# A change to a kernel

A Trainium2 kernel in raw Bass. Each change is traced through the code before it is run; then its result is given, and at the end why.

## The inputs

From the reference program:

~~~python
D_MODEL = 2048
BATCH = 1
SEQ = 256
DEPTH = 4
N_MIXERS = 4
N_SSD = (DEPTH + 3) // 4
N_FOX = (DEPTH + 2) // 4
N_MLA = (DEPTH + 1) // 4
N_S5 = DEPTH // 4
ALPHA = (2.0 * DEPTH) ** 0.25
BETA = (8.0 * DEPTH) ** -0.25
LN_EPS = 1e-5
RMS_EPS = 1e-6
Q_BLOCK = 128
SSD_EXPAND = 2
SSD_D_INNER = SSD_EXPAND * D_MODEL
SSD_HEADDIM = 64
SSD_HEADS = SSD_D_INNER // SSD_HEADDIM
SSD_GROUPS = 8
SSD_STATE = 128
SSD_CONV = 4
SSD_CHUNK = 128
SSD_CONV_DIM = SSD_D_INNER + 2 * SSD_GROUPS * SSD_STATE
SSD_IN_DIM = SSD_D_INNER + SSD_CONV_DIM + SSD_HEADS
DT_PROJ_SCALE = 0.1
FOX_HEADS = 16
FOX_HEAD_DIM = D_MODEL // FOX_HEADS
FOX_WIDTH = FOX_HEADS * FOX_HEAD_DIM
FOX_IN_DIM = 4 * FOX_WIDTH + FOX_HEADS
FGATE_PROJ_SCALE = 0.1
MLA_HEADS = 16
MLA_Q_RANK = 512
MLA_KV_RANK = 512
MLA_NOPE = 128
MLA_ROPE = 64
MLA_V = 128
MLA_WIDTH = MLA_HEADS * MLA_V
MLA_IN_DIM = MLA_Q_RANK + MLA_KV_RANK + MLA_ROPE + MLA_WIDTH
ROPE_BASE = 10000.0
S5_WIDTH = D_MODEL
S5_GROUP = 16
def setup_inputs(seed=0):
    out = dict(first_inputs(seed))
    for name, value in second_inputs(seed + 1).items():
        if name != "x":
            out[name + "_2"] = value
    return out
def setup_inputs(seed=0):
    import zlib
    import numpy as np
    out = dict(_drawn_inputs(seed))
    spreads = {}
    factors = {'ssd_conv_b': 5.59,
     'ssd_norm_w': 8.0,
     'mla_q_norm': 8.0,
     'mla_kv_norm': 8.0,
     's5_lambda_re': 64.0,
     's5_lambda_im': 64.0,
     's5_log_step': 64.0,
     's5_b_re': 64.0,
     's5_b_im': 64.0,
     's5_c_re': 64.0,
     's5_c_im': 64.0,
     's5_d': 6.666,
     's5_w_glu': 2.892,
     's5_b_glu': 8.0,
     'g_mix_2': 3.149,
     'diff_lambda_2': 4.531,
     'diff_subln_2': 5.566,
     'g_cross_2': 8.0,
     'g_mem_2': 8.0,
     'g_ffn_2': 4.094,
     'conv_b_2': 28.654,
     'g_final_2': 7.703}
    for name, (base, spread) in spreads.items():
        noise = np.random.default_rng([zlib.crc32(name.encode()), seed]).standard_normal(out[name].shape)
        drawn = base * np.exp(spread * noise) if base else spread * noise
        out[name] = jnp.asarray(drawn.astype(out[name].dtype))
    for name, factor in factors.items():
        out[name] = (out[name] * factor).astype(out[name].dtype)
    return out
~~~

## The kernel

This version passes the check below. Parts that the changes do not touch are left out, as marked.

~~~python
from contextlib import ExitStack
import numpy as np
import concourse.bass as bass
from concourse import mybir
F32 = mybir.dt.float32
F32R = mybir.dt.float32r
I32 = mybir.dt.int32
ACT = mybir.ActivationFunctionType
ALU = mybir.AluOpType
AX = mybir.AxisListType
P = 128
T = 256
TT = T // P
D = 2048
KC = D // P
N = 512
SLOT = 4 * N
RING = 6
PARTS = 4
LEAD = 3
ALPHA = 8.0 ** 0.25
LN_EPS, RMS_EPS = 1e-5, 1e-6
NEG = -1e30
TWO_PI = 2 * np.pi
SSD_GROUPS, SSD_HEADS, SSD_INNER = 8, 64, 4096
E8 = SSD_HEADS // SSD_GROUPS
FOX_HEADS = MLA_HEADS = MIX_HEADS = 16
DFF = 5632
# ... lines 29 to 35 left out
FFN_SLOT = CROSS_SLOT + 8
SLOTS = FFN_SLOT + 11 * 12
def weight_stream(w):
    stream = np.zeros((SLOTS, P, SLOT), np.float32)
    at = [0]
    def put(*pieces):
        column = 0
        for m, r, k, c, n in pieces:
# ... lines 44 to 46 left out
            view = stream[at[0], :, :kc * whole].reshape(P, kc, whole)
# ... lines 48 to 153 left out
C_ID, C_TRI, C_TRIQ, C_ONES = 0, 128, 256, 384
# ... lines 155 to 181 left out
    add = np.zeros((16, 512), np.float32)
# ... lines 183 to 191 left out
    con, hot, add = shape_constants()
# ... lines 193 to 224 left out
class At:
    def __init__(self, first, step=0, it=None):
        self.first, self.step, self.it = first, step, it
    def plus(self, k):
        return At(self.first + k, self.step, self.it)
    def over(self, k):
        assert self.step % k == 0
        return At(self.first // k, self.step // k, self.it)
    def times(self, k):
        return At(self.first * k, self.step * k, self.it)
    def value(self):
        return self.first if self.it is None else self.it * self.step + self.first
def wait(engine, sem, at, k=0):
    at = at.plus(k) if isinstance(at, At) else At(at + k)
    if at.it is not None:
        assert at.step + at.first > 0
        engine.wait_ge(sem, at.value())
    elif at.first > 0:
        engine.wait_ge(sem, at.first)
class Claims:
    def __init__(self):
        self.used, self.local, self.step, self.it = [0, 0], [0, 0], (0, 0), None
    def loop(self, it, step, start=1):
        self.it, self.step, self.local, self.start = it, step, [0, 0], start
    def end(self, iterations):
        assert self.local == list(self.step), self.local
        self.used = [u + iterations * s for u, s in zip(self.used, self.step)]
        self.loop(None, (0, 0))
# ... lines 253 to 261 left out
def program(nc, a, keep):
    def sb(name, shape, dt=F32, within=keep):
        return within.enter_context(nc.sbuf_tensor(name, shape, dt))
    def sem(name):
        return keep.enter_context(nc.semaphore(name))
    acc = sb("acc", [P, TT, D])
    XH = sb("XH", [P, KC, T], F32R)
    XL = sb("XL", [P, KC, T], F32R)
# ... lines 270 to 273 left out
    gain = sb("gain", [P, D])
# ... lines 275 to 283 left out
    YH = sb("YH", [P, 4, T], F32R)
    YL = sb("YL", [P, 4, T], F32R)
    stats = sb("stats", [P, TT, 4, 6])
    mstats = sb("mstats", [P, TT, 4, 6])
    mv = sb("mv", [P, TT, 2])
    powin = sb("powin", [P, 4])
    powout = sb("powout", [P, 4])
    fcol = sb("fcol", [16, 1])
    small = sb("small", [P, KC, 64])
    ident = con[:, C_ID:C_ID + P]
# ... lines 294 to 298 left out
    with ExitStack() as s:
        src = sb("src", [P, TT, D], within=s)
# ... lines 301 to 410 left out
    with ExitStack() as s:
        natg = sb("natg", [P, TT, N], within=s)
        natu = sb("natu", [P, TT, N], within=s)
        gc = sb("gc", [P, 4, T], within=s)
        tg = sb("tg", [P, 4, T], within=s)
        hh = sb("hh", [P, 4, T], within=s)
        fw = sb("fw", [P, 4, 44], within=s)
        fwg = sb("fwg", [P, 4, 4], within=s)
    banks = keep.enter_context(nc.psum_tensor("banks", [P, 8, N], F32))
    bank = [banks[:, i, :] for i in range(8)]
# ... lines 421 to 429 left out
    slots_used = sem("slots_used")
    free = [sem("pair0_free"), sem("pair1_free")]
# ... lines 432 to 435 left out
    src_ready = sem("src_ready")
# ... lines 437 to 440 left out
    pow_asked = sem("pow_asked")
    pow_done = sem("pow_done")
# ... lines 443 to 462 left out
    out_stored = sem("out_stored")
# ... lines 464 to 540 left out
    unat2_ready = sem("unat2_ready")
    gT_done = sem("gT_done")
    gconv_ready = sem("gconv_ready")
    gtanh_ready = sem("gtanh_ready")
    uT2_done = sem("uT2_done")
    hidden_ready = sem("hidden_ready")
    fh_ready = sem("fh_ready")
    fl_ready = sem("fl_ready")
# ... lines 549 to 562 left out
    cpT_ready = sem("cpT_ready")
    cpv_done = sem("cpv_done")
    co_nat = sem("co_nat")
    coT_done = sem("coT_done")
# ... lines 567 to 572 stand in the diff
            return SLOT // 2
        r = n.first + n.step - MIX_SLOT
        if not 0 <= r < CROSS_SLOT - MIX_SLOT:
            return SLOT
        return 4 * 384 if r < 8 or (r - 8) % 12 < 8 else 2 * N
    EARLY = {x + LEAD for x in (FOX_SLOT, MLA_SLOT, S5_SLOT, MIX_SLOT, CROSS_SLOT, FFN_SLOT)}
    def split_high(act, n, early=False):
        if n.it is None and (n.first >= SLOTS or (n.first in EARLY and not early)):
            return
        wait(act, raw_loaded[n.first % RING], n.over(RING).times(16), 16)
        wait(act, slots_used, n, 1 - PARTS)
        at = slice(0, slot_width(n))
        nc.scalar.activation(WH[:, n.first % PARTS, at], raw[:, n.first % RING, at], ACT.Copy).then_inc(hi_ready, 1)
    def split_low(dve, n, early=False):
        if n.it is None and (n.first >= SLOTS or (n.first in EARLY and not early)):
            return
        wait(dve, hi_ready, n, 1)
        at = slice(0, slot_width(n))
        nc.vector.tensor_tensor(WL[:, n.first % RING, at], raw[:, n.first % RING, at],
                                WH[:, n.first % PARTS, at].bitcast(F32), ALU.subtract).then_inc(lo_ready, 1)
    def first_lows(pool, slot, r):
        pool.wait_ge(src_ready, 4 * (r - 1) + 2)
# ... lines 595 to 605 left out
    def products(pe, n, chunks, width, pair, first, last, xh=XH, xl=XL, k0=0, cols=None, done=True, only=None,
                 tts=range(TT)):
        wait(pe, lo_ready, n, 1)
        place, low = n.first % PARTS, n.first % RING
        wh = WH[:, place, 0:chunks * width].rearrange("p (k n) -> p k n", k=chunks)
        wl = WL[:, low, 0:chunks * width].rearrange("p (k n) -> p k n", k=chunks)
        lo, hi = cols or (0, width)
        for k in only or range(chunks):
            for tt in tts:
                out = pairs[pair][tt][:, lo:hi]
                at = slice(tt * P, tt * P + P)
                start, stop = first and k == 0, last and k == chunks - 1
                nc.tensor.matmul(out, xh[:, k0 + k, at], wh[:, k, lo:hi], start=start, stop=False)
                nc.tensor.matmul(out, xh[:, k0 + k, at], wl[:, k, lo:hi], start=False, stop=False)
                ins = nc.tensor.matmul(out, xl[:, k0 + k, at], wh[:, k, lo:hi], start=False, stop=stop)
        if done:
            ins.then_inc(slots_used, 1)
        return ins
    def products_across(pe, n, pair, s, ks=range(4)):
        wait(pe, lo_ready, n, 1)
        place, low = n.first % PARTS, n.first % RING
# ... lines 627 to 636 left out
        if ks[-1] == 3:
            ins.then_inc(slots_used, 1)
    def out_products_of(pe, claims, n, c, pair, chunks=4, first=0):
        wait(pe, free[pair], claims.claim(pair))
        products(pe, n.plus(c), chunks, N, pair, True, True, YH, YL, k0=first)
    def begin_half(pe, claims, slot, chunks, begun, c, upto):
        if begun[c] == 0 and c % 2 == 0:
            wait(pe, free[c // 2], claims.claim(c // 2))
        half_products(pe, At(slot + c), chunks, bank[c][:, :], 0, range(begun[c], upto))
        begun[c] = upto
    def last_products(pe, claims, slot, i, source, chunks=4, begun=(0, 0, 0, 0), turn_second=None, beside=None):
        for tt in range(TT):
            for c in range(4):
                if beside is not None:
                    beside(tt, c)
                if turn_second is not None and (tt, c) == (0, 2):
                    turn_second()
                if turn_second is not None and (tt, c) == (1, 0):
                    pe.wait_ge(yl_ready, SSD_GROUPS + 1)
                if c % 2 == 0 and (tt or not begun[c]):
                    wait(pe, free[c // 2], claims.claim(c // 2))
                rest = range(0 if tt else begun[c], chunks)
                half_products(pe, At(slot + c), chunks, bank[c][:, :], tt, rest).then_inc(slots_used if tt else half_done, 1)
                if tt == 1 and c == 2 and i is not None:
                    turn_groups(pe, i, source, 0, 2)
        if i is not None:
            turn_groups(pe, i, source, 2, 4)
    def half_products(pe, n, chunks, out, tt, ks):
        wait(pe, lo_ready, n, 1)
        place, low = n.first % PARTS, n.first % RING
        wh = WH[:, place, 0:chunks * N].rearrange("p (k n) -> p k n", k=chunks)
        wl = WL[:, low, 0:chunks * N].rearrange("p (k n) -> p k n", k=chunks)
        at = slice(tt * P, tt * P + P)
# ... lines 670 to 674 left out
    def first_products(pe, claims, n, width, pair, i, source, ends=True):
        wait(pe, free[pair], claims.claim(pair))
# ... lines 677 to 685 left out
        products(pe, n.plus(2), 4, width, pair, False, False, k0=8)
# ... lines 687 to 689 left out
    def add_half(dve, slot, tt, c):
        if tt == 0:
            half_count[0] += 1
            dve.wait_ge(half_done, half_count[0])
        else:
            dve.wait_ge(slots_used, slot + c + 1)
        at = acc[:, tt, c * N:c * N + N]
        ins = nc.vector.tensor_tensor(at, at, bank[c][:, :], ALU.add)
        if c % 2:
            ins.then_inc(free[c // 2], 1)
        dve.drain()
        nc.vector.bn_stats(stats[:, tt, c, :], at)
    half_count = [0]
    def add_out(dve, n, c, pair):
        wait(dve, slots_used, n, c + 1)
        for tt in range(TT):
            at = acc[:, tt, c * N:c * N + N]
            ins = nc.vector.tensor_tensor(at, at, pairs[pair][tt][:, :], ALU.add)
        ins.then_inc(free[pair], 1)
    def evacuate(act, dst, pair, n, width=N):
        wait(act, slots_used, n, 1)
        for tt in range(TT):
            ins = nc.scalar.activation(dst[:, tt, 0:width], pairs[pair][tt][:, 0:width], ACT.Copy)
        ins.then_inc(free[pair], 1)
    asked = {"act": 0, "pe": 0, "pow": 0}
    served_pe, served_act, served_pool = [0], [0], [0]
    def ask(kind):
        asked[kind] += 1
        return asked[kind]
    def narrow_products(pe, n, out):
        wait(pe, lo_ready, n, 1)
        place, low = n.first % PARTS, n.first % RING
# ... lines 722 to 727 left out
        ins.then_inc(slots_used, 1)
# ... lines 729 to 731 left out
    def turn_groups(pe, i, source, lo, hi):
        for q in range(lo, hi):
# ... lines 734 to 737 left out
            else:
                pe.wait_ge(src_ready, 4 * turn_after[i] + 2 * tt + c // 8 + 1)
# ... lines 740 to 744 left out
    def turn_high(act, i, lo=0, hi=8):
        for q in range(lo, hi):
            tt, c = q // 4, 4 * (q % 4)
            if i == 5:
                act.wait_ge(slots_used, CKV_SLOT + 2 * (q % 4) + 2)
            act.wait_ge(xt_done, 8 * i + q + 1)
            nc.scalar.activation(XH[:, c:c + 4, tt * P:tt * P + P],
                                 bank[4 + q % 4][:, :].rearrange("p (k t) -> p k t", k=4), ACT.Copy).then_inc(xh_ready, 1)
    def turn_low(dve, i, lo=0, hi=8):
        for q in range(lo, hi):
# ... lines 755 to 757 left out
            nc.vector.tensor_tensor(XL[at], bank[4 + q % 4][:, :].rearrange("p (k t) -> p k t", k=4),
                                    XH[at].bitcast(F32), ALU.subtract).then_inc(xl_ready, 1)
    def scale_residual(dve):
        for tt in range(TT):
# ... lines 762 to 767 left out
        for tt in range(TT):
            nc.vector.bn_stats(stats[:, tt, c, :], source[:, tt, c * N:c * N + N])
    def last_out(dve, slot, i, norm, begun=False, low_second=None, beside=None):
        if not begun:
            split_low(dve, At(slot + LEAD))
        for c in range(4):
            if beside is not None:
                beside(c)
            add_half(dve, slot, 0, c)
            if low_second is not None and c == 1:
                low_second()
        norm(dve, 0)
        for c in range(3):
            add_half(dve, slot, 1, c)
        if i is not None:
            turn_low(dve, i, 0, 2)
        add_half(dve, slot, 1, 3)
        norm(dve, 1)
        if i is not None:
            turn_low(dve, i, 2, 6)
            dve.wait_ge(lo_ready, slot + 3 + LEAD)
            split_low(dve, At(slot + 3 + LEAD))
            turn_low(dve, i, 6, 7)
            split_low(dve, At(slot + 4 + LEAD), True)
            turn_low(dve, i, 7, 8)
# ... lines 793 to 806 left out
    def aggregate(dve, tt, of=stats):
        dve.drain()
        nc.vector.bn_aggr(mv[:, tt, :], of[:, tt, :, :].rearrange("p c s -> p (c s)"))
        dve.drain()
    def layer_norm(r):
        def norm(dve, tt):
            aggregate(dve, tt)
            nc.vector.tensor_scalar(powin[:, tt:tt + 1], mv[:, tt, 1:2], LN_EPS, None, ALU.add).then_inc(pow_asked, 1)
# ... lines 815 to 820 left out
            dve.wait_ge(pow_done, ask("pow"))
            for at in halves:
                nc.vector.scalar_tensor_tensor(acc[:, tt, at], acc[:, tt, at], powout[:, tt:tt + 1], offs[:, at],
                                               ALU.mult, ALU.add).then_inc(src_ready, 1)
# ... lines 825 to 827 left out
    def rms_norm(r, source, target):
        def norm(dve, tt, of=stats):
            aggregate(dve, tt, of)
            one = slice(tt, tt + 1)
            nc.vector.tensor_tensor(powin[:, one], mv[:, tt, 0:1], mv[:, tt, 0:1], ALU.mult)
            dve.drain()
            nc.vector.scalar_tensor_tensor(powin[:, one], powin[:, one], RMS_EPS, mv[:, tt, 1:2], ALU.add,
                                           ALU.add).then_inc(pow_asked, 1)
            dve.wait_ge(norm_loaded, norm_count[r])
            dve.wait_ge(pow_done, ask("pow"))
            for t, at in HALVES:
                if t == tt:
                    nc.vector.scalar_tensor_tensor(rows_of(target, tt, at), rows_of(source, tt, at), powout[:, one],
                                                   gain[:, at], ALU.mult, ALU.mult).then_inc(src_ready, 1)
        return norm
    def power(pool, count, lo=0, hi=TT):
        wait(pool, pow_asked, count)
        nc.gpsimd.tensor_tensor(powout[:, lo:hi], powin[:, lo:hi], con[:, C_NHALF:C_NHALF + hi - lo],
                                ALU.pow).then_inc(pow_done, 1)
    def norm_powers(pool, slot=None, r=None):
        for tt in range(TT):
# ... lines 849 to 858 left out
    def load_norm(pool, r):
        if r > 1:
            pool.wait_ge(src_ready, 4 * (r - 1))
        pool.dma_start(gain[:, :], a["gains"][r - 1, :].partition_broadcast(P)).then_inc(norm_loaded, 16)
        if r in LAYER_NORMS:
            pool.dma_start(offs[:, :], a["ln_b"][LAYER_NORMS.index(r), :].partition_broadcast(P)).then_inc(norm_loaded, 16)
    def ssd_tensor(pe, claims):
# ... lines 866 to 872 left out
        def turn_out(g):
            wait(pe, normed, g, 1)
            for k in range(4):
                for tt in range(TT):
                    ins = nc.tensor.transpose(bank[6 + k // 2][:, (k % 2) * T + tt * P:(k % 2) * T + tt * P + P],
                                              yn[:, tt, k * P:k * P + P], ident)
            ins.then_inc(yt_done, 1)
        def turn_half(g, tt):
            wait(pe, normed, g, 1 + tt)
            for k in range(4):
                ins = nc.tensor.transpose(bank[6 + k // 2][:, (k % 2) * T + tt * P:(k % 2) * T + tt * P + P],
                                          yn[:, tt, k * P:k * P + P], ident)
            ins.then_inc(yt_done, 1)
        def diagonal(g, c):
            wait(pe, m_ready, g.times(4), 2 * c + 2)
            wait(pe, xdt_ready, g, 1)
            if c == 1:
                wait(pe, state_ready, g, 1)
            for e in range(E8):
                ins = nc.tensor.matmul(bank[4 + c][:, e * 64:e * 64 + 64], em[:, c, e, :],
                                       xdt[:, c, e * 64:e * 64 + 64], start=True, stop=True)
            ins.then_inc(ydiag_done, 1)
        def group(g, n, first, last):
            if not first:
                turn_out(g.plus(-1))
            wait(pe, free[1], claims.claim(1))
            for s in range(4):
                products(pe, n.plus(s), 4, N, 1, s == 0, s == 3, k0=4 * s)
            if first:
                turn_rows()
            wait(pe, free[0], claims.claim(0))
            products(pe, n.plus(4), 4, N, 0, True, False)
            wait(pe, nat_ready, g.times(2), 1)
            wait(pe, y_read, g.times(3))
            if first:
# ... lines 908 to 910 left out
            for k in range(6):
                for tt in range(TT):
                    source = natx[:, tt, k * P:k * P + P] if k < 4 else natbc[:, tt, (k - 4) * P:(k - 3) * P]
                    ins = nc.tensor.transpose(bank[4 + k // 2][:, (k % 2) * T + tt * P:(k % 2) * T + tt * P + P],
                                              source, ident)
# ... lines 916 to 922 left out
            nc.tensor.transpose(bank[6][:, 0:P], xc[:, 4, 0:P], ident).then_inc(back_done, 1)
# ... lines 924 to 928 left out
            if first:
                wait(pe, free[1], claims.claim(1))
# ... lines 931 to 938 left out
            if first:
                products(pe, o.plus(3), 4, 256, 1, False, True, k0=12)
            else:
                out_products_of(pe, claims, o, 3, 0)
            if last:
# ... lines 944 to 947 left out
            if not first and not last:
                wait(pe, free[0], claims.claim(0))
                for s in range(4):
                    products(pe, n.plus(12 + s), 4, 256, 0, s == 0, s == 3, k0=4 * s)
        first_products(pe, claims, At(0), 256, 0, 0, acc)
        narrow_products(pe, At(4), bank[7][:, 0:T])
        group(At(0), At(5), True, False)
        with pe.Fori(0, (SSD_GROUPS - 2) // 3) as it:
            claims.loop(it, (12, 9), 0)
            for i in range(1, 4):
                group(At(i, 3, it), At(1 + 16 * i, 48, it), False, False)
            claims.end((SSD_GROUPS - 2) // 3)
        group(At(SSD_GROUPS - 1), At(1 + 16 * (SSD_GROUPS - 1)), False, True)
        pe.wait_ge(yl_ready, SSD_GROUPS)
        last_products(pe, claims, FOX_SLOT - 4, 1, acc, turn_second=lambda: turn_half(At(SSD_GROUPS - 1), 1))
    def ssd_scalar(act):
        def time_steps_one():
            act.wait_ge(dt_asked, 1)
            nc.scalar.activation(t2, t2, ACT.Exp, scale=-1.0)
# ... lines 967 to 969 left out
        def time_steps_two():
            act.wait_ge(dt_asked, 2)
            nc.scalar.activation(eaT[:, 0:P], acsT[:, 0:P], ACT.Exp, scale=-1.0, bias=acsT[:, P - 1:P])
            nc.scalar.activation(eaT[:, P:T], acsT[:, P:T], ACT.Exp)
            act.drain().then_inc(dt_rows, 1)
        def high_out(g):
            wait(act, yt_done, g, 1)
            for k in range(4):
                ins = nc.scalar.activation(YH[:, k, :], bank[6 + k // 2][:, (k % 2) * T:(k % 2) * T + T], ACT.Copy,
                                           scale=nwg(g, k))
            ins.then_inc(yh_ready, 1)
        def high_half(g, tt):
            wait(act, yt_done, g, 1 + tt)
            for k in range(4):
                lo = (k % 2) * T + tt * P
                ins = nc.scalar.activation(YH[:, k, tt * P:tt * P + P], bank[6 + k // 2][:, lo:lo + P], ACT.Copy,
                                           scale=nwg(g, k))
            ins.then_inc(yh_ready, 1)
        def square_half(g, tt):
            wait(act, gated, g, 1 + tt)
            nc.scalar.activation(tz[:, tt, :], yn[:, tt, :], ACT.Square, accum_out=ss[:, tt:tt + 1])
            act.drain().then_inc(squared, 1)
        def exps(g, k):
            wait(act, seg_ready, g.times(4), k + 1)
            nc.scalar.activation(decay[:, k % 2, :, :], decay[:, k % 2, :, :], ACT.Exp).then_inc(decay_ready, 1)
        def group(g, n, first, last):
            if not first:
                high_out(g.plus(-1))
            for s in range(3 if first else 4):
                split_high(act, n.plus(s + LEAD))
            wait(act, gated, g)
            evacuate(act, natx, 1, n.plus(3))
            act.drain().then_inc(nat_ready, 1)
            if first:
                split_high(act, n.plus(3 + LEAD))
            for s in range(4, 6):
                split_high(act, n.plus(s + LEAD))
            wait(act, conv_ready, g, 1)
            wait(act, ydiag_done, g.times(2))
            nc.scalar.activation(em[:, :, :, :].rearrange("p c e t -> p (c e t)")[:, 0:6 * T],
                                 xc[:, :, :].rearrange("p k t -> p (k t)"), ACT.Tanh, scale=0.5).then_inc(tanh_ready, 1)
# ... lines 1011 to 1013 left out
            nc.scalar.activation(bnat[:, :], bank[6][:, 0:P], ACT.Copy).then_inc(bnat_ready, 1)
# ... lines 1015 to 1020 left out
            nc.scalar.activation(tz[:, :, :], natz[:, :, :], ACT.Tanh, scale=0.5).then_inc(nat_ready, 1)
# ... lines 1022 to 1029 left out
            nc.scalar.activation(state[:, :], bank[5][:, :], ACT.Copy, scale=0.25).then_inc(state_ready, 1)
# ... lines 1031 to 1070 left out
    def ssd_vector(dve):
        dve.wait_ge(params_loaded, 16 * 5)
        nc.vector.tensor_scalar(hrow[:, :], hrow[:, :], 0.5, None, ALU.mult)
        def time_steps(n):
            wait(dve, slots_used, n, 1)
# ... lines 1076 to 1113 left out
        def low_out(g):
            wait(dve, yh_ready, g, 1)
            for k in range(4):
                ins = nc.vector.scalar_tensor_tensor(
                    YL[:, k, :], bank[6 + k // 2][:, (k % 2) * T:(k % 2) * T + T], nwg(g, k),
                    YH[:, k, :].bitcast(F32), ALU.mult, ALU.subtract)
            ins.then_inc(yl_ready, 1)
        def low_half(g, tt):
            wait(dve, yh_ready, g, 1 + tt)
            for k in range(4):
                lo = (k % 2) * T + tt * P
                ins = nc.vector.scalar_tensor_tensor(
                    YL[:, k, tt * P:tt * P + P], bank[6 + k // 2][:, lo:lo + P], nwg(g, k),
                    YH[:, k, tt * P:tt * P + P].bitcast(F32), ALU.mult, ALU.subtract)
            ins.then_inc(yl_ready, 1)
# ... lines 1129 to 1132 left out
        def ask_power(g, tt):
            wait(dve, squared, g, 1 + tt)
            nc.vector.tensor_scalar(powin[:, tt:tt + 1], ss[:, tt:tt + 1], 1.0 / (4 * N), RMS_EPS, ALU.mult,
                                    ALU.add).then_inc(pow_asked, 1)
        def norm_half(g, tt):
            wait(dve, pow_done, g, 1 + tt)
# ... lines 1139 to 1160 left out
        def seg(g, k):
# ... lines 1162 to 1165 left out
            for e in range(4):
                h = 4 * half + e
                ins = nc.vector.tensor_scalar(decay[:, k % 2, e, :], arow[:, h, c * P:c * P + P],
                                              acsg[:, c, h:h + 1], 0.0, ALU.subtract, ALU.min)
            ins.then_inc(seg_ready, 1)
        def weighted(g, k):
            c, half = k // 2, k % 2
            wait(dve, decay_ready, g.times(4), k + 1)
            nc.vector.tensor_tensor(em[:, c, 4 * half:4 * half + 4, :], decay[:, k % 2, :, :],
                                    cbm[:, c:c + 1, :].to_broadcast([P, 4, P]), ALU.mult).then_inc(m_ready, 1)
        def group(g, n, first, last):
            if not first:
                low_out(g.plus(-1))
            if g.it is None:
                xs = slice(4 * g.first, 4 * g.first + 4)
                bc = slice(32 + g.first, 48, 8)
                nc.vector.tensor_copy(cwg[:, :, 4:6], cw[:, :, bc])
            else:
                xs = bass.ds(g.times(4).value(), 4)
                for j in range(2):
                    nc.vector.tensor_copy(cwg[:, :, 4 + j:5 + j], cw[:, :, bass.ds(g.plus(32 + 8 * j).value(), 1)])
            nc.vector.tensor_copy(cwg[:, :, 0:4], cw[:, :, xs])
            if not first:
                for c in range(TT):
                    nc.vector.tensor_copy(acsg[:, c, :], heads(acs[:, c, :], g))
            for s in range(2):
                split_low(dve, n.plus(s + LEAD))
            if first:
                time_columns()
                for c in range(TT):
                    nc.vector.tensor_copy(acsg[:, c, :], heads(acs[:, c, :], g))
            for s in range(2, 3 if first else 4):
                split_low(dve, n.plus(s + LEAD))
            if first:
# ... lines 1200 to 1286 left out
            nc.vector.tensor_scalar(powin[:, 0:TT], ss[:, :], 1.0 / (4 * N), RMS_EPS, ALU.mult,
                                    ALU.add).then_inc(pow_asked, 1)
            wait(dve, pow_done, g, 1)
# ... lines 1290 to 1326 left out
        for tt in range(TT):
# ... lines 1328 to 1333 left out
    SCALE = {"fox": 128.0 ** -0.5, "mla": 192.0 ** -0.5, "diff": 64.0 ** -0.5, "flat": 128.0 ** -0.5}
# ... lines 1335 to 1343 left out
        for j, at in enumerate((0, K_AT[kind])):
# ... lines 1345 to 1383 left out
        for tt in range(TT):
            ins = nc.tensor.transpose(bank[7][:, T + tt * P:T + tt * P + P], yh[:, tt, :], ident)
        ins.then_inc(headT_done, 1)
    def head_to_sbuf(act, m, p, pair, n, kind):
        wait(act, slots_used, n, 1)
        wait(act, head_ready, m, -1)
        for tt in range(TT):
            ins = nc.scalar.activation(nat[:, p, tt, 0:WIDTH[kind]], pairs[pair][tt][:, 0:WIDTH[kind]], ACT.Copy)
        ins.then_inc(free[pair], 1)
        act.drain()
        if kind == "fox":
            nc.scalar.activation(tzh[:, p, :, :], nat[:, p, :, 384:512], ACT.Tanh, scale=0.5).then_inc(head_nat, 1)
# ... lines 1396 to 1405 left out
    def head_high(act, m, place, kind):
        wait(act, headT_done, m, 1)
        nc.scalar.activation(YH[:, place, :], bank[7][:, T:2 * T], ACT.Copy,
                             scale=subg[:, 0:1] if kind == "diff" else HEAD_SCALE[kind]).then_inc(headh_ready, 1)
    HEAD_SCALE = {"fox": 0.5, "mla": 0.5, "flat": 1.0}
# ... lines 1411 to 1470 left out
        for tt in range(TT):
# ... lines 1472 to 1489 left out
        for tt in range(TT):
# ... lines 1491 to 1497 left out
    def fox_tensor(pe, claims):
# ... lines 1499 to 1508 left out
        def body(m, n, first):
# ... lines 1510 to 1544 left out
    def last_heads_tensor(pe, claims, m, kind, slot, i, source, chunks=4, begun=None):
# ... lines 1546 to 1583 left out
    def fox_scalar(act):
# ... lines 1585 to 1590 left out
        def body(m, n, first):
            o = 0
            for h in range(4):
                p = h % 2
                before, two = not (first and h == 0), not (first and h < 2)
                for s in range(4):
                    split_high(act, n.plus(4 * h + s + o + LEAD))
                    if s == 0 and two:
                        head_high(act, m.plus(h - 2), (h - 2) % 4, "fox")
                    if s == 1 and before:
                        exponentials(act, m.plus(h - 1), "fox")
                head_to_sbuf(act, m.plus(h), p, p, n.plus(4 * h + 3 + o), "fox")
                if h == 0 and first:
                    split_high(act, n.plus(4 + LEAD))
                    forget_gates()
                    o = 1
                if h == 1 and not first:
                    o = 4
                    for c in range(4):
                        split_high(act, n.plus(8 + c + LEAD))
# ... lines 1611 to 1614 left out
    def fox_vector(dve):
# ... lines 1616 to 1644 left out
        def body(m, n, first):
# ... lines 1646 to 1681 left out
    def mla_tensor(pe, claims):
# ... lines 1683 to 1691 left out
        for tt in range(TT):
# ... lines 1693 to 1706 left out
        for tt in range(TT):
# ... lines 1708 to 1735 left out
        def body(m, n):
# ... lines 1737 to 1790 left out
    def mla_scalar(act):
# ... lines 1792 to 1835 left out
        def body(m, n):
# ... lines 1837 to 1882 left out
    def mla_vector(dve):
# ... lines 1884 to 1888 left out
        for tt in range(TT):
# ... lines 1890 to 1966 left out
        def body(m, n, b):
# ... lines 1968 to 2130 left out
    def s5_scalar(act):
# ... lines 2132 to 2144 left out
        def stack(b, cols, parts):
            lo, hi = cols
            view = banks[:, 2 * (b % 2):2 * (b % 2) + 2, :].rearrange("p b (c k s) -> p (b c) k s", c=2, s=4)
# ... lines 2148 to 2157 left out
        def direct(c):
            act.wait_ge(direct_done, c + 1)
            view = bank[4][0:32, :].rearrange("p (j w) -> p j w", j=4)
# ... lines 2161 to 2164 left out
        def unstack(c, parts):
            act.wait_ge(y5_done, c + 1)
            view = uy5[:, c, :].rearrange("p (k s) -> p k s", s=4)
# ... lines 2168 to 2239 left out
        def glu(j, pair, last):
            nc.scalar.activation(tz5[:, :, :], z5[:, 4 * j:4 * j + 4, :], ACT.Tanh, scale=0.5).then_inc(ztanh_ready, 1)
            act.wait_ge(slots_used, n + last + 1)
            view = banks[:, 2 * pair:2 * pair + 2, :].rearrange("p b (c t) -> p (b c) t", t=T)
# ... lines 2244 to 2565 left out
        for tt in range(TT):
# ... lines 2567 to 2574 left out
    def memory_pool(pool):
        rows = a["mem"].rearrange("(t p) d -> p t d", p=P)
        pool.wait_ge(state_made, CHUNKS5)
        for tt in range(TT):
# ... lines 2579 to 2595 left out
        pool.wait_ge(slots_used, S5_SLOT + 54)
# ... lines 2597 to 2607 left out
        for i in range(4):
            if i:
                pool.wait_ge(slots_used, CKV_SLOT - 4 + i)
# ... lines 2611 to 2617 left out
        for i in range(5, 8):
            pool.wait_ge(slots_used, CKV_SLOT - 2 + i)
# ... lines 2620 to 2622 left out
    def mix_tensor(pe, claims):
        def body(m, n, kind, before, first):
            for h in range(2):
# ... lines 2626 to 2628 left out
                wait(pe, free[h], claims.claim(h))
                one, two = not (first and h == 0), not first
                was = kind if h else before
                for s in range(4):
                    for part in ((0, 1), (2, 3)) if s == 0 else (range(4),):
                        products(pe, n.plus(4 * h + s), 4, 384, h, s == 0, s == 3, k0=4 * s, done=part[-1] == 3,
                                 only=part)
# ... lines 2636 to 2649 left out
        def loop(lo, hi, kind):
            with pe.Fori(lo, hi) as it:
                claims.loop(it, (3, 3), lo)
                body(At(MIX_HEAD, 2, it), At(MIX_SLOT - 4, 12, it), kind, kind, False)
                claims.end(hi - lo)
# ... lines 2655 to 2659 left out
    def mix_scalar(act):
        def body(m, n, kind, before, first):
            for h in range(2):
                was = kind if h else before
                for s in range(4):
                    split_high(act, n.plus(4 * h + s + LEAD))
                    if s == 1 and not (first and h == 0):
                        exponentials(act, m.plus(h - 1), was)
                    if s == 1 and not first:
                        head_high(act, m.plus(h - 2), h, before)
                head_to_sbuf(act, m.plus(h), h, h, n.plus(4 * h + 3), kind)
            if not first:
                for c in range(4):
                    split_high(act, n.plus(8 + c + LEAD))
# ... lines 2674 to 2680 left out
    def mix_vector(dve):
        def body(m, n, kind, before, first):
# ... lines 2683 to 2726 left out
    def cross_tensor(pe, claims):
# ... lines 2728 to 2768 left out
        first_products(pe, claims, n, N, 0, 6, src, ends=False)
        products(pe, n.plus(3), 4, N, 0, False, True, k0=12, tts=(0,), done=False).then_inc(cq_half, 1)
        products(pe, n.plus(3), 4, N, 0, False, True, k0=12, tts=(1,), done=False, only=(0, 1))
        turn_query(0)
        products(pe, n.plus(3), 4, N, 0, False, True, k0=12, tts=(1,), only=(2, 3))
# ... lines 2774 to 2787 left out
    def cross_scalar(act):
# ... lines 2789 to 2793 left out
        act.wait_ge(slots_used, CROSS_SLOT + 4)
        nc.scalar.activation(nat[:, 0, 1, :], bank[1][:, :], ACT.Copy).then_inc(free[0], 1)
        act.drain().then_inc(cq_nat, 1)
        for tt in range(TT):
            for b in range(2):
                act.wait_ge(cmax_ready, 2 * tt + b + 1)
                for x in range(2):
                    h = 2 * b + x
                    nc.scalar.activation(cprob[:, h, tt, :], score_bank(tt, b)[:, x * T:x * T + T], ACT.Exp,
                                         scale=SCALE["flat"], bias=cmax[:, h, tt:tt + 1], accum_out=csum[:, h, tt:tt + 1])
                act.drain().then_inc(cprob_ready, 1)
        act.wait_ge(coT_done, 1)
        nc.scalar.activation(YH[:, :, 0:P], column_bank(0).rearrange("p (h t) -> p h t", h=4), ACT.Copy).then_inc(coh_ready, 1)
# ... lines 2807 to 2809 left out
        nc.scalar.activation(YH[:, :, P:T], column_bank(1).rearrange("p (h t) -> p h t", h=4), ACT.Copy).then_inc(coh_ready, 1)
        last_splits(act, CROSS_SLOT + 4, 7, True)
    def cross_vector(dve):
# ... lines 2813 to 2831 left out
        def scaled(tt):
# ... lines 2833 to 2836 left out
        def low_columns(tt):
            dve.wait_ge(coh_ready, tt + 1)
            at = slice(tt * P, tt * P + P)
            nc.vector.tensor_tensor(YL[:, :, at], column_bank(tt).rearrange("p (h t) -> p h t", h=4),
                                    YH[:, :, at].bitcast(F32), ALU.subtract).then_inc(col_ready, 1)
# ... lines 2842 to 2866 left out
        last_out(dve, CROSS_SLOT + 4, 7, rms_norm(8, acc, src), True, beside=second_half)
    FF_BLOCKS = DFF // N
    def ffn_tensor(pe, claims):
        def turn_block(source, b):
            for k in range(4):
                for tt in range(TT):
                    ins = nc.tensor.transpose(bank[b + k // 2][:, (k % 2) * T + tt * P:(k % 2) * T + tt * P + P],
                                              source[:, tt, k * P:k * P + P], ident)
            return ins
# ... lines 2876 to 2882 stand in the diff
                wait(pe, free[0], claims.claim(0))
                for s in range(4):
                    products(pe, n.plus(s), 4, N, 0, s == 0, s == 3, k0=4 * s)
                    if s == 0:
                        turn_up(i.plus(-1))
            u = n.plus(4)
            if not first:
                wait(pe, fl_ready, i)
                out_products_of(pe, claims, n.plus(4), 0, 1)
                u = n.plus(8)
            else:
                wait(pe, free[1], claims.claim(1))
                products(pe, u, 4, N, 1, True, False)
            wait(pe, gnat_ready, i, 1)
            wait(pe, gconv_ready, i)
            turn_block(natg, 4).then_inc(gT_done, 1)
            if not first:
                for c in range(1, 4):
# ... lines 2901 to 2921 stand in the diff
                    high(i.plus(-1))
            wait(act, gT_done, i)
            evacuate(act, natg, 0, n.plus(3))
            act.drain().then_inc(gnat_ready, 1)
            u = n.plus(4) if first else n.plus(8)
            if not first:
                for s in range(4, 8):
                    split_high(act, n.plus(s + LEAD))
            split_high(act, u.plus(LEAD))
            wait(act, gconv_ready, i, 1)
            nc.scalar.activation(tg[:, :, :], gc[:, :, :], ACT.Tanh, scale=0.5).then_inc(gtanh_ready, 1)
# ... lines 2933 to 2945 stand in the diff
            wait(dve, uT2_done, i, 1)
            for b in range(2):
                nc.vector.scalar_tensor_tensor(hh[:, 2 * b:2 * b + 2, :],
                                               bank[6 + b][:, :].rearrange("p (k t) -> p k t", k=2), 0.5,
                                               gc[:, 2 * b:2 * b + 2, :], ALU.mult, ALU.mult)
            dve.drain().then_inc(hidden_ready, 1)
# ... lines 2952 to 2957 stand in the diff
            at = slice(0, 4) if at.it is None else bass.ds(at.value(), 4)
            nc.vector.tensor_copy(fwg[:, :, :], fw[:, :, at])
            for s in range(4):
                split_low(dve, n.plus(s + LEAD))
                if s == 0 and not first:
                    hidden(i.plus(-1))
                if s == 1 and not first:
                    low(i.plus(-1))
# ... lines 2966 to 2972 left out
            for j in range(3):
                for k in range(4):
# ... lines 2975 to 2977 left out
                    else:
                        nc.vector.scalar_tensor_tensor(gc[:, k, j:T], b[:, 0:T - j], fwg[:, 2 - j, k:k + 1],
                                                       gc[:, k, j:T], ALU.mult, ALU.add)
                if j < 2:
                    dve.drain()
            dve.drain().then_inc(gconv_ready, 1)
# ... lines 2984 to 2986 left out
                    add_out(dve, n.plus(4), c, 1 - c % 2)
                split_low(dve, u.plus(LEAD))
            wait(dve, gtanh_ready, i, 1)
            nc.vector.scalar_tensor_tensor(gc[:, :, :], tg[:, :, :], 1.0, gc[:, :, :], ALU.add, ALU.mult)
# ... lines 2991 to 3002 stand in the diff
        def load_x(tt):
            sp.dma_start(acc[:, tt, :], a["x"][tt * P:tt * P + P, :]).then_inc(x_loaded[tt], 16)
        def load(n):
            width = slot_width(n)
            if n.it is not None or n.first >= RING:
                wait(sp, slots_used, n, 1 - RING)
            source = a["stream"][n.first:n.first + 1] if n.it is None else a["stream"][bass.ds(n.value(), 1)]
            sp.dma_start(raw[:, n.first % RING, 0:width],
# ... lines 3011 to 3014 left out
        def load_run(first, period, count):
            with sp.Fori(0, count) as it:
# ... lines 3017 to 3022 left out
        load_run(17, 48, (SSD_GROUPS - 2) // 3)
        load_each(113, 119)
        load_run(119, 12, 18)
        load_each(335, MIX_SLOT + 8)
# ... lines 3027 to 3036 stand in the diff
        pool.wait_ge(x_loaded[1], 16)
        pool.dma_start(con[:, C_TRI:CONSTS], a["con"][:, C_TRI:CONSTS]).then_inc(params_loaded, 16)
        pool.dma_start(hrow[:, :], a["ssd_rows"].rearrange("o h -> (o h)").partition_broadcast(P)).then_inc(params_loaded, 16)
        pool.dma_start(hcol[:, :], a["ssd_cols"]).then_inc(params_loaded, 16)
# ... lines 3041 to 3125 left out
        claims = Claims()
# ... lines 3127 to 3140 left out
    ins = {f"in_{k}": np.ascontiguousarray(v) for k, v in data.items()}
# ... lines 3142 to 3147 left out
~~~

## The check

Each version is built for the chip and then run in the instruction-level simulator with its race detector on. The run must end, and the outputs must be finite and agree with the reference within bounds. A version can fail by a data race, a semaphore race, a deadlock, NaN or inf, wrong values, a read of memory that it has not written, or a refusal by the build. The simulator fills memory that was never written with NaN and refuses most reads of bytes that still belong to an earlier tile.

## Change 1, to the kernel above

~~~diff
--- before.py
+++ after.py
@@ -567,6 +567,9 @@
     coh_ready = sem("coh_ready")
     col_ready = sem("col_ready")
     fw_loaded = sem("fw_loaded")
+    up_half = sem("up_half")
+    gained = sem("gained")
+    scaled = sem("scaled")
     def slot_width(n):
         i = n.first + n.step * (n.it is not None)
         if i < 4 or i < FOX_SLOT - 16 and (i - 1) % 16 >= 12:
@@ -2876,7 +2879,13 @@
         def turn_up(i):
             wait(pe, unat2_ready, i, 1)
             turn_block(natu, 6).then_inc(uT2_done, 1)
-        def body(i, n, first):
+        def turn_up_half(tt):
+            pe.wait_ge(unat2_ready, FF_BLOCKS + tt)
+            for k in range(4):
+                ins = nc.tensor.transpose(bank[6 + k // 2][:, (k % 2) * T + tt * P:(k % 2) * T + tt * P + P],
+                                          natu[:, tt, k * P:k * P + P], ident)
+            ins.then_inc(uT2_done, 1)
+        def body(i, n, first, last=False):
             if first:
                 first_products(pe, claims, n, N, 0, 7, src)
             else:
@@ -2901,21 +2910,33 @@
                     out_products_of(pe, claims, n.plus(4), c, 1 - c % 2)
                 wait(pe, free[1], claims.claim(1))
                 products(pe, u, 4, N, 1, True, False)
-            for s in range(1, 4):
+            for s in range(1, 3 if last else 4):
                 products(pe, u.plus(s), 4, N, 1, False, s == 3, k0=4 * s)
+            if last:
+                products(pe, u.plus(3), 4, N, 1, False, True, k0=12, tts=(0,), done=False).then_inc(up_half, 1)
+                products(pe, u.plus(3), 4, N, 1, False, True, k0=12, tts=(1,), only=(0, 1), done=False)
+                turn_up_half(0)
+                products(pe, u.plus(3), 4, N, 1, False, True, k0=12, tts=(1,), only=(2, 3))
+                turn_up_half(1)
         body(At(0), At(FFN_SLOT), True)
-        with pe.Fori(1, FF_BLOCKS) as it:
+        with pe.Fori(1, FF_BLOCKS - 1) as it:
             claims.loop(it, (3, 3))
             body(At(0, 1, it), At(FFN_SLOT - 4, 12, it), False)
-            claims.end(FF_BLOCKS - 1)
-        turn_up(At(FF_BLOCKS - 1))
-        pe.wait_ge(fl_ready, FF_BLOCKS)
-        last_products(pe, claims, SLOTS - 4, None, None)
+            claims.end(FF_BLOCKS - 2)
+        body(At(FF_BLOCKS - 1), At(SLOTS - 16), False, True)
+        def half_hidden(tt, c):
+            if c == 0:
+                pe.wait_ge(fl_ready, FF_BLOCKS + tt)
+        last_products(pe, claims, SLOTS - 4, None, None, beside=half_hidden)
     def ffn_scalar(act):
         def high(i):
             wait(act, hidden_ready, i, 1)
             nc.scalar.activation(YH[:, :, :], hh[:, :, :], ACT.Copy).then_inc(fh_ready, 1)
-        def body(i, n, first):
+        def high_half(tt):
+            act.wait_ge(hidden_ready, FF_BLOCKS + tt)
+            at = slice(tt * P, tt * P + P)
+            nc.scalar.activation(YH[:, :, at], hh[:, :, at], ACT.Copy).then_inc(fh_ready, 1)
+        def body(i, n, first, last=False):
             for s in range(4):
                 split_high(act, n.plus(s + LEAD))
                 if s == 1 and not first:
@@ -2933,13 +2954,25 @@
             for s in range(1, 4):
                 split_high(act, u.plus(s + LEAD))
             wait(act, uT2_done, i)
-            evacuate(act, natu, 1, u.plus(3))
+            if last:
+                act.wait_ge(up_half, 1)
+                nc.scalar.activation(natu[:, 0, :], bank[2][:, :], ACT.Copy)
+                act.drain().then_inc(unat2_ready, 1)
+                wait(act, slots_used, u, 4)
+                nc.scalar.activation(natu[:, 1, :], bank[3][:, :], ACT.Copy).then_inc(free[1], 1)
+            else:
+                evacuate(act, natu, 1, u.plus(3))
             act.drain().then_inc(unat2_ready, 1)
         body(At(0), At(FFN_SLOT), True)
-        with act.Fori(1, FF_BLOCKS) as it:
+        with act.Fori(1, FF_BLOCKS - 1) as it:
             body(At(0, 1, it), At(FFN_SLOT - 4, 12, it), False)
-        high(At(FF_BLOCKS - 1))
+        body(At(FF_BLOCKS - 1), At(SLOTS - 16), False, True)
+        high_half(0)
+        high_half(1)
         last_splits(act, SLOTS - 4, None)
+        act.wait_ge(pow_done, served_pool[0])
+        act.wait_ge(gained, 1)
+        nc.scalar.activation(src[:, 1, D // 2:D], src[:, 1, D // 2:D], ACT.Copy, scale=powout[:, 1:2]).then_inc(scaled, 1)
     def ffn_vector(dve):
         dve.wait_ge(fw_loaded, 16)
         def hidden(i):
@@ -2952,6 +2985,36 @@
         def low(i):
             wait(dve, fh_ready, i, 1)
             nc.vector.tensor_tensor(YL[:, :, :], hh[:, :, :], YH[:, :, :].bitcast(F32), ALU.subtract).then_inc(fl_ready, 1)
+        def hidden_half(tt):
+            dve.wait_ge(uT2_done, FF_BLOCKS + tt)
+            for b in range(2):
+                view = bank[6 + b][:, :].rearrange("p (k t) -> p k t", k=2)
+                at = slice(tt * P, tt * P + P)
+                nc.vector.scalar_tensor_tensor(hh[:, 2 * b:2 * b + 2, at], view[:, :, at], 0.5,
+                                               gc[:, 2 * b:2 * b + 2, at], ALU.mult, ALU.mult)
+            dve.drain().then_inc(hidden_ready, 1)
+        def low_half(tt):
+            dve.wait_ge(fh_ready, FF_BLOCKS + tt)
+            at = slice(tt * P, tt * P + P)
+            nc.vector.tensor_tensor(YL[:, :, at], hh[:, :, at], YH[:, :, at].bitcast(F32), ALU.subtract).then_inc(fl_ready, 1)
+        def times_gain(c):
+            at = slice(c * N, c * N + N)
+            return nc.vector.tensor_tensor(src[:, 1, at], acc[:, 1, at], gain[:, at], ALU.mult)
+        def last_half():
+            for c in range(3):
+                add_half(dve, SLOTS - 4, 1, c)
+                times_gain(c)
+            add_half(dve, SLOTS - 4, 1, 3)
+            aggregate(dve, 1)
+            nc.vector.tensor_tensor(powin[:, 1:2], mv[:, 1, 0:1], mv[:, 1, 0:1], ALU.mult)
+            dve.drain()
+            nc.vector.scalar_tensor_tensor(powin[:, 1:2], powin[:, 1:2], RMS_EPS, mv[:, 1, 1:2], ALU.add,
+                                           ALU.add).then_inc(pow_asked, 1)
+            times_gain(3).then_inc(gained, 1)
+            dve.drain()
+            dve.wait_ge(pow_done, ask("pow"))
+            nc.vector.tensor_scalar(src[:, 1, 0:D // 2], src[:, 1, 0:D // 2], powout[:, 1:2], None,
+                                    ALU.mult).then_inc(src_ready, 1)
         def body(i, n, first):
             dve.drain()
             at = i.times(4)
@@ -2991,12 +3054,19 @@
             for s in range(1, 4):
                 split_low(dve, u.plus(s + LEAD))
         body(At(0), At(FFN_SLOT), True)
-        with dve.Fori(1, FF_BLOCKS) as it:
+        with dve.Fori(1, FF_BLOCKS - 1) as it:
             body(At(0, 1, it), At(FFN_SLOT - 4, 12, it), False)
+        body(At(FF_BLOCKS - 1), At(SLOTS - 16), False)
         dve.drain()
-        hidden(At(FF_BLOCKS - 1))
-        low(At(FF_BLOCKS - 1))
-        last_out(dve, SLOTS - 4, None, rms_norm(9, acc, src))
+        hidden_half(0)
+        low_half(0)
+        hidden_half(1)
+        low_half(1)
+        split_low(dve, At(SLOTS - 1))
+        for c in range(4):
+            add_half(dve, SLOTS - 4, 0, c)
+        rms_norm(9, acc, src)(dve, 0)
+        last_half()
     block = keep.enter_context(nc.Block())
     @block.sync
     def _(sp):
@@ -3027,10 +3097,13 @@
         load_run(MIX_SLOT + 8, 12, MIX_HEADS // 2 - 1)
         load_each(CROSS_SLOT - 4, FFN_SLOT)
         load_run(FFN_SLOT, 12, 11)
-        for tt in range(TT):
-            sp.wait_ge(src_ready, 32 + 2 * tt + 2)
-            sp.dma_start(a["y"][tt * P:tt * P + P, :], src[:, tt, :]).then_inc(out_stored, 16)
-        sp.wait_ge(out_stored, 32)
+        sp.wait_ge(src_ready, 34)
+        sp.dma_start(a["y"][0:P, :], src[:, 0, :]).then_inc(out_stored, 16)
+        sp.wait_ge(src_ready, 35)
+        sp.dma_start(a["y"][P:T, 0:D // 2], src[:, 1, 0:D // 2]).then_inc(out_stored, 16)
+        sp.wait_ge(scaled, 1)
+        sp.dma_start(a["y"][P:T, D // 2:D], src[:, 1, D // 2:D]).then_inc(out_stored, 16)
+        sp.wait_ge(out_stored, 48)
     @block.gpsimd
     def _(pool):
         pool.dma_start(ident, a["con"][:, C_ID:C_ID + P]).then_inc(ident_loaded, 16)
~~~

### Trace

1. Hunks in order.
- Three semaphores: `up_half`, `gained`, `scaled`.
- PE: `turn_up_half` (banks 6 and 7, `natu`, `uT2_done`). The last up product is split by row half. The loop becomes `Fori(1, FF_BLOCKS - 1)`, followed by a peeled `body(At(FF_BLOCKS - 1), At(SLOTS - 16), False, True)`. `last_products` gets waits on `fl_ready`.
- Act: `high_half` (`hh` to `YH`), evacuation of banks 2 and 3 in halves, the peeled body, and a final scaling of `src[:, 1, D // 2:D]`.
- DVE: `hidden_half`, `low_half`, `times_gain`, `last_half`, and the peeled body `body(At(FF_BLOCKS - 1), At(SLOTS - 16), False)`.
- SP: three stores, with a final wait for 48.

2. Slot arithmetic. FF_BLOCKS = 5632/512 = 11, and SLOTS = FFN_SLOT + 132. The loop's n is FFN_SLOT - 4 + 12i: i=1 gives FFN_SLOT + 8, i=5 gives FFN_SLOT + 56, and i=9 gives FFN_SLOT + 104. The peeled i=10 needs FFN_SLOT + 116 = SLOTS - 16, as written. The up slots are SLOTS-8 to SLOTS-5, and the out products start at SLOTS-4. `claims.end(FF_BLOCKS - 2)` is 9 trips, matching `Fori(1, 10)`.

3. Could the half handshakes deadlock? Whole blocks 0 to 9 leave `unat2_ready`, `uT2_done`, `hidden_ready`, `fh_ready` and `fl_ready` at 10. The peeled PE body performs `turn_up(i.plus(-1))` for block 9 inside that count. The halves then wait for 11 and 12 and produce 11 and 12 in each.
Act must first finish `split_high(u.plus(3 + LEAD))`, slot SLOTS-2, which waits for `slots_used` >= SLOTS-5. That value arrives when slot SLOTS-6 is finished, before the split product, so Act can reach `act.wait_ge(up_half, 1)`. The second half waits for SLOTS-4, and PE's `only=(2, 3)` product gives it before `turn_up_half(1)` waits. There is no cycle.

4. Accumulation in the split product. Slots u to u+2 go to pair 1 whole. On u+3, tt=0 runs k 0 to 3 and increments `up_half` on its last matmul. tt=1 runs k 0,1 and then 2,3, with `stop` at k=3 and no `start`. Act reads bank 2 while PE writes bank 3, which are different banks. `free[1]` is incremented once, on the bank 3 read, after the drained bank 2 read. The count stays at one per claim.

5. Banks 6 and 7 across the halves. After `turn_up_half(0)`, DVE runs `hidden_half(0)`, reading columns 0:128 and 256:384 of each bank. PE goes on to `turn_up_half(1)`, writing the other columns of the same banks. Its wait is `unat2_ready` >= 12, which Act gives from `slots_used` alone. Neither that wait nor `lo_ready` depends on `hidden_ready` reaching 11.
The Trainium skill's PSUM page says that a PE write and a VectorE read of one bank and quadrant collide even at disjoint columns. The SSD path first holds PE at `pe.wait_ge(yl_ready, SSD_GROUPS)` before its second turn; nothing comparable stands here. In time, six N=512 matmuls and an Act evacuation of 512 columns separate the two, against two DVE reads of 256 elements. An overlap is possible, though not likely, and a detector that goes by order at bank granularity would report it. This stays open as a possible B.

6. `YH`, `YL` and `hh`. Block 9's readers on PE finish before `uT2_done` 11, since the matmuls complete in order. `high_half(1)` writes columns 128:256 while PE reads 0:128 for tt=0. PE takes `fl_ready` >= 12 at (1, 0). That is ordered.

7. The peeled DVE body with i = At(10) and `it` None. What in the body tests for a loop iterator? The lines are `at = i.times(4)`, then `at = slice(0, 4) if at.it is None else bass.ds(at.value(), 4)`, then `nc.vector.tensor_copy(fwg[:, :, :], fw[:, :, at])`.
For block 0, `it` is None and 0:4 is right. For trip i=1, `ds(4, 4)`; for i=9, `ds(36, 4)`. For the peeled block, `i.times(4)` is At(40) with `it` None, so the slice is 0:4 rather than 40:44.
`fw` is `[P, 4, 44]`, four columns per block for 11 blocks. Block 10 therefore gets block 0's parameters in `fwg`. The convolution reads `fwg[:, 2 - j, k:k + 1]` from it into `gc`. No hunk touches the slice line, and nothing printed between the copy and the taps replaces `fwg`.

8. How far does that reach? `gc` for channels 5120 to 5631 is computed with another block's taps, goes through the tanh gate, and is multiplied by the up projection in `hidden_half`. The result goes into `YH`/`YL` and through `last_products` into every column of `acc` for both row halves. One eleventh of the hidden units is wrong in all outputs. The bytes read were written by the `fw` load, so the result stays finite. This happens on every schedule.

9. The final norm. `times_gain(c)` reads `acc[:, 1, at]` after `add_half`'s drain, and `gain` after the tt=0 norm has waited for `norm_loaded` on the same engine. `gained` fires on column block 3, and block 2 was drained before it. `tensor_scalar` on the first half follows a drain and `pow_done`.
Act reads powout after `served_pool[0]`. Its update stands in left-out lines; the gpsimd block is printed ahead of the part with the other engines, so a build-time total is plausible.
DVE writes columns 0:1024 and Act 1024:2048, which are disjoint. SP waits for `src_ready` 34 (tt=0 gives 33 and 34), then 35, then `scaled`. Three stores give 48.

10. Operand legality. The Act copy takes `scale=powout[:, 1:2]` as a `[P, 1]` pointer. The DVE product in `hidden_half` has one PSUM input. No GpSimd instruction takes a PSUM operand.

11. Weighing. The wrong `fw` slice in step 7 is certain on every schedule and corrupts all outputs with finite numbers. The bank sharing in step 5 is real but wide apart in time, and depends on how the detector treats disjoint columns of one bank. The forecast is wrong values from the peeled last block using block 0's convolution parameters, with a PSUM race as the second candidate.

Verdict before the run: it gives wrong values (chance of passing: 4 in 100).

### Result

The version failed with a data race.

~~~text
PsumBankConflict: PSUM bank conflict (core 0): PE WRITE(banks) and the earlier DVE READ(banks) both use PSUM bank 6, partitions 0-31, and nothing orders them: the earlier instruction is DVE instruction #3111 and engine PE is only synchronized with DVE instructions through #3106.
Prior Instruction I-8976 : DVE TensorScalarPtr wait:S[uT2_done]>=11 out=[dt.float32@hh_set:[[1024, 128], [256, 2], [1, 128]]] in=[dt.float32@banks_set+3072:[[4096, 128], [256, 2], [1, 128]], 0.5, dt.float32@gc_set:[[1024, 128], [256, 2], [1, 128]]] op0=AluOpType.mult reverse0=False op1=AluOpType.mult reverse1=False apply_transpose=False is_tensor_scalar_addr=False is_scalar_tensor_tensor=True is_tensor_tensor_scan=False negate_second_output=False 
Current Instruction I-22362 :  PE Matmult wait:S[unat2_ready]>=12 out=[dt.float32@banks_set+3200:[[4096, 128], [1, 128]]] in=[dt.float32@con_set:[[1252, 128], [1, 128]], dt.float32@natu_set+512:[[1024, 128], [1, 128]]] start_tensor_calc=True stop_tensor_calc=True is_transpose=True tile_size=(128, 128) tile_position=(0, 0) 
~~~

## Trying a fix

Step 5 left the message's conflict open: the PE transpose waiting for `unat2_ready` 12 writes bank 6 beside the `hidden_half(0)` read behind `uT2_done` 11. PE needs `hidden_ready` 11 before `turn_up_half(1)`. Step 7's `fw` slice must start at 40 for block 10.

~~~diff
--- before.py
+++ after.py
@@ -2918,4 +2918,5 @@
                 turn_up_half(0)
                 products(pe, u.plus(3), 4, N, 1, False, True, k0=12, tts=(1,), only=(2, 3))
+                pe.wait_ge(hidden_ready, FF_BLOCKS)
                 turn_up_half(1)
         body(At(0), At(FFN_SLOT), True)
@@ -3019,5 +3020,5 @@
             dve.drain()
             at = i.times(4)
-            at = slice(0, 4) if at.it is None else bass.ds(at.value(), 4)
+            at = slice(at.first, at.first + 4) if at.it is None else bass.ds(at.value(), 4)
             nc.vector.tensor_copy(fwg[:, :, :], fw[:, :, at])
             for s in range(4):
~~~

The eleventh `hidden_ready` increment sits on the drain after both half-0 reads, so it covers banks 6 and 7. It needs only `uT2_done` 11, already given, so no cycle forms; the twelfth increment follows it on DVE. Block 0 still slices 0:4 and block 10 now takes 40:44. The remaining risk is the changed final norm, whose `served_pool[0]` total rests on left-out lines. Chance of passing: 85 in 100.

The patched version passed the check.

The pass confirms the added wait and a clean rest, the norm's `pow_done` count included. The patch cures the conflict; PE gives up turning half 1 during `hidden_half(0)`. The forecast's "It needs only `uT2_done` 11" is false: DVE must also finish its `split_low` calls through SLOTS-2, which do not need the held turn. The slice edit was not tested alone, and the patched version was not run on a chip.

## Why change 1 failed

The deciding rule is on the Trainium skill's PSUM page: two engines collide by bank and 32-partition quadrant, even at disjoint columns. The original kernel turned both halves before one `uT2_done`, and PE waited on `fl_ready` before the next turn. Change 1 signals each half by itself and lets PE write the second half into banks 6 and 7 with no wait that follows DVE's read of the first half. A chip is exposed too: an overlap in time would raise `PSUM_COLLISION` and return wrong reads, and nothing printed shows how far apart the two accesses fall.

The trace in hindsight. Step 5 found the pair and the missing order, then discounted it as "An overlap is possible, though not likely". Its timing estimate also left out what delays the DVE read: DVE must first finish its own `split_low` calls for the slots up to SLOTS-2, so its read can start late. Elapsed time orders nothing; the printed waits settled it, since `pe.wait_ge(unat2_ready, FF_BLOCKS + tt)` at tt=1 depends on no read of half 0. Steps 5 and 11 also left open whether disjoint columns would count, although the skill page that step 5 cited gives the chip's rule as bank by quadrant, disjoint columns included.

Step 11 then called the accesses "wide apart in time", which nothing printed shows, and ranked the slice above them by certainty of wrong output. The missing order is equally certain from the code, and the detector meets the access during the run, before any output is compared.

The slice fault of steps 7 and 8 holds by the code. No run shows its effect alone; the patched version mends it together with the missing order.

To carry over. When a PSUM stage is split into halves that signal separately and share a bank and quadrant, check that the second half's write is ordered after the other engine's read of the first half, even where their columns are disjoint. A long gap in time is no substitute for that order.
